# A change to a kernel

A Trainium2 kernel in Tile. Each change is traced through the code before it is run; then its result is given, and at the end why.

## The inputs

From the reference program:

~~~python
D_MODEL = 1024
BATCH = 1
SEQ = 256
DEPTH = 1
ATTN_HEADS = 16
HEAD_DIM = 64
ATTN_WIDTH = ATTN_HEADS * HEAD_DIM
DILATED_PATTERNS = ((128, 1), (512, 4), (2048, 16))
SSD_HEADS = 16
SSD_HEAD_DIM = 64
SSD_WIDTH = SSD_HEADS * SSD_HEAD_DIM
SSD_GROUPS = 2
SSD_HEADS_PER_GROUP = SSD_HEADS // SSD_GROUPS
SSD_STATE = 128
SSD_CHUNK = 128
CONV_WIDTH = 5
XBC_WIDTH = SSD_WIDTH + 2 * SSD_GROUPS * SSD_STATE
MIX_WIDTH = ATTN_WIDTH + SSD_WIDTH
IN_PROJ_WIDTH = 3 * ATTN_WIDTH + SSD_WIDTH + XBC_WIDTH + 2 * SSD_HEADS
N_EXPERTS = 32
TOP_K = 4
EXPERT_FF = 1024
SWIGLU_ALPHA = 1.702
SWIGLU_LIMIT = 7.0
RMS_EPS = 1e-6
N_MOD = 6
kernel_name = 'hybrid_dilated_attn_ssd_moe_block'
~~~

The reference program's inputs, by name, type and shape:

~~~text
x: float32 [1, 256, 1024]
c: float32 [1, 1024]
w_ada: float32 [1, 1024, 6144]
b_ada: float32 [1, 6144]
g_pre_mix: float32 [1, 1024]
g_post_mix: float32 [1, 1024]
w_in: float32 [1, 1024, 5664]
conv_w: float32 [1, 5, 1536]
conv_b: float32 [1, 1536]
dt_bias: float32 [1, 2, 16]
a_log: float32 [1, 2, 16]
d_skip: float32 [1, 16]
g_ssd_norm: float32 [1, 1024]
w_out: float32 [1, 2048, 1024]
g_pre_ffn: float32 [1, 1024]
g_post_ffn: float32 [1, 1024]
w_router: float32 [1, 1024, 32]
b_router: float32 [1, 32]
w_gate_up: float32 [1, 32, 1024, 2048]
b_gate_up: float32 [1, 32, 2048]
w_down: float32 [1, 32, 1024, 1024]
b_down: float32 [1, 32, 1024]
~~~

## The kernel

This version passes the check below. Parts that the changes do not touch are left out, as marked.

~~~python
from contextlib import ExitStack
import numpy as np
import concourse.bass as bass
import concourse.tile as tile
from concourse import mybir
from concourse._compat import with_exitstack
F32 = mybir.dt.float32
F32R = mybir.dt.float32r
BF16 = mybir.dt.bfloat16
I32 = mybir.dt.int32
AF = mybir.ActivationFunctionType
OP = mybir.AluOpType
ET = mybir.EngineType
PSUM = bass.MemoryType.PSUM
P = 128
S = 256
D = 1024
KD = D // P
NE = 32
FF = 1024
HEADS = 16
C = 64
NBLK = S // C
# ... lines 24 to 34 stand in the diff
    p = np.arange(P)
# ... lines 36 to 46 stand in the diff
        e3=(row % 32 == np.arange(NE)[None, :]) & (row < 96),
        blk=row // 32 == np.arange(4)[None, :],
        dist=dist, lnc=np.where(count > 0, np.log(np.maximum(count, 1)), NEG))
    def pack(names):
        return np.ascontiguousarray(np.concatenate([t[n] for n in names], axis=1).astype(np.float32))
    return pack(KEEP), pack(KEEPB), pack(MIXC)
def views(t, sizes):
    o, got = 0, {}
    for n, w in sizes.items():
        got[n] = t[:, o:o + w]
# ... lines 57 to 59 left out
def tile_hybrid_block(
    ctx: ExitStack,
    tc: tile.TileContext,
    x, c, w_ada, b_ada, g_pre_mix, g_post_mix, w_in, conv_w, conv_b, dt_bias, a_log,
    d_skip, g_ssd_norm, w_out, g_pre_ffn, g_post_ffn, w_router, b_router,
    w_gate_up, b_gate_up, w_down, b_down, keep, keepb, mixc, out,
    dbg=None,
):
    nc = tc.nc
    pe, act, dve, pool, sp = nc.tensor, nc.scalar, nc.vector, nc.gpsimd, nc.sync
    ctx.enter_context(tc.manual_schedule())
    out_rows = out[0]
    def tap(name, ap):
        if dbg is not None and name in dbg:
            act.dma_start(dbg[name], ap)
    loads = []
# ... lines 76 to 93 stand in the diff
    W_MOE = len(loads)
    for e in range(NE):
        for k in range(KD):
            add_k(w_gate_up[0, e], k, 1, 0, 2 * FF)
        for k in range(0, KD, 2):
            add_k(w_down[0, e], k, 2, 0, D)
    free, wt, wpool = [], {}, {}
    ring = {"next": 0, "done": 0}
    def consumed(n):
        while ring["done"] < n:
            free.append(wpool[ring["done"]])
            ring["done"] += 1
        while free and ring["next"] < len(loads):
            i, pl = ring["next"], free.pop(0)
            shape, src = loads[i]
            t = pl.tile([P, SLOT], F32, name=f"w{i}", tag="w")
            sp.dma_start(t.rearrange("p (k n) -> p k n", k=shape[1]), src.rearrange("(k p) n -> p k n", p=P))
            wt[i], wpool[i] = t, pl
            ring["next"] += 1
    wa = ctx.enter_context(tc.tile_pool(name="wa", bufs=RING_A, side="right"))
    pers = ctx.enter_context(tc.tile_pool(name="pers", bufs=1))
    free.extend([wa] * RING_A)
# ... lines 116 to 133 stand in the diff
    dve.memset(ones_b, 1.0)
    def rstd_of(dst, ssum):
        dve.tensor_scalar(dst, ssum, 1.0 / D, EPS, op0=OP.mult, op1=OP.add)
        pool.tensor_tensor(out=dst, in0=dst, in1=nhalf, op=OP.pow)
    lg = pers.tile([P, 2, NE], F32, name="lg")
    mask = pers.tile([P, 2, NE], F32, name="mask")
    mask_b = pers.tile([P, 2, NE], BF16, name="mask_b")
    top = pers.tile([P, 2, 8], F32, name="top")
    mix_pools = ExitStack()
    mx = mix_pools.enter_context(tc.tile_pool(name="mx", bufs=1))
    mp = mix_pools.enter_context(tc.tile_pool(name="mp", bufs=1, space=PSUM))
    def ps(tag, bufs):
        return mp.tile([P, 512], F32, name="ps_" + tag, tag=tag, bufs=bufs)
    def big(name):
        return mx.tile([P, 1040], F32, name=name, tag="big", bufs=5)
    def blk(tag):
        return mx.tile([P, S], F32, name="blk_" + tag, tag="blk_" + tag, bufs=KD)
    mcx = mx.tile([P, 768], F32, name="mcx")
    dist, lnc = mcx[:, 0:384], mcx[:, 384:768]
# ... lines 153 to 159 stand in the diff
    part_pools = ExitStack()
    wp = part_pools.enter_context(tc.tile_pool(name="wp", bufs=1))
    in_pools = ExitStack()
    mi = in_pools.enter_context(tc.tile_pool(name="mi", bufs=1))
    hh_ = mi.tile([P, KD, S], F32, name="hh")
    hl_ = mi.tile([P, KD, S], F32, name="hl")
    hh, hl = hh_.bitcast(F32R), hl_.bitcast(F32R)
    cvb = mi.tile([P, 4, S], F32, name="cvb")
    cbm = mi.tile([P, 2, 512], F32, name="cbm")
    mct = mi.tile([P, 384], F32, name="mct")
    le_ones, ones_ge, le_f, ge_f = mct[:, 0:256], mct[:, 128:384], mct[:, 0:128], mct[:, 256:384]
    vec = cvb[:, 0, :].rearrange("p (a n) -> p a n", a=2)
    dtc = mi.tile([P, 4], F32, name="dtc")
    dsk = mx.tile([P, 8], F32, name="dsk")
    wdt = cvb[:, 1, :].rearrange("p (k n) -> p k n", k=KD)
    act.dma_start(xt, x[0].rearrange("(t p) d -> p t d", p=P))
    vo = {}
# ... lines 177 to 209 stand in the diff
    for t in range(2):
        dve.tensor_scalar(xn[:, t, :], xt[:, t, :], tiny[:, 2 + t:3 + t], None, op0=OP.mult)
# ... lines 212 to 228 stand in the diff
            while bg_list:
                try:
                    next(bg_list[0])
                    break
                except StopIteration:
                    bg_list.pop(0)
            else:
# ... lines 236 to 275 stand in the diff
        src = ptx[k // 2][:, (k % 2) * 256:(k % 2) * 256 + 256]
        full = big("hfull")[:, 0:S]
# ... lines 278 to 283 stand in the diff
        act.activation(hi.bitcast(F32R), src, AF.Copy)
        (dve, pool)[a].tensor_sub(lo.bitcast(F32R), src, hi)
        if a:
            consumed(i + 1)
        return hi.bitcast(F32R), lo.bitcast(F32R)
    def mm3(out_ap, a, b, first, last):
        (ah, al), (bh_, bl) = a, b
        for i, (u, v) in enumerate(((ah, bh_), (ah, bl), (al, bh_))):
            pe.matmul(out_ap, u, v, start=first and i == 0, stop=last and i == 2, skip_group_check=True)
    def unit(pj, h, hi, lo, tokens):
        hi3, lo3 = [w.rearrange("p (k n) -> p k n", k=4) for w in (hi, lo)]
        for kk in range(4):
            k = 4 * h + kk
            for i in range(2):
                cs = slice(128 * i, 128 * i + 128)
                a, b = (hi3[:, kk, cs], lo3[:, kk, cs]), (hh[:, k, :], hl[:, k, :])
                if tokens:
                    a, b = (hh[:, k, cs], hl[:, k, cs]), (hi3[:, kk, :], lo3[:, kk, :])
                mm3(pj[:, 256 * i:256 * i + 256], a, b, k == 0 and i == 0, k == KD - 1)
    halo = big("halo").rearrange("p (i n) -> p i n", i=4)
    pool.memset(halo[:, :, 0:2], 0.0)
    pool.memset(halo[:, :, S + 2:S + 4], 0.0)
    def conv_in(pj, n):
        xr = halo[:, 2 * (n % 2):2 * (n % 2) + 2, :]
        act.activation(xr[:, :, 2:S + 2], pj.rearrange("p (i s) -> p i s", i=2), AF.Copy)
        return xr
    def conv_taps(xr, chs):
# ... lines 311 to 317 stand in the diff
        for t in range(1, 5):
            for i in range(2):
# ... lines 320 to 326 stand in the diff
            parts[m] = split(W_IN[order[m // 2]], m % 2)
    ahead(0)
    pdt = ps("pj", 3)
    for k in range(KD):
        mm3(pdt[:, 0:S], (wdr[0][:, k], wdr[1][:, k]),
            (hh[:, k, :], hl[:, k, :]), k == 0, k == KD - 1)
    def softplus_dt():
        u, a_, s_, s2, pp, dd = [flat_v[0:64, S * i:S * i + S] for i in range(6)]
        dve.tensor_scalar(u, pdt[0:64, 0:S], dtc[0:64, 0:1], None, op0=OP.add)
        dve.scalar_tensor_tensor(a_, u, -1.0, u, op0=OP.mult, op1=OP.max)
        act.activation(dtc[32:64, 2:3], dtc[32:64, 1:2], AF.Exp)
        act.activation(a_, a_, AF.Exp, scale=-1.0)
        dve.tensor_scalar(dtc[32:64, 3:4], dtc[32:64, 2:3], -1.0, None, op0=OP.mult)
        dve.tensor_scalar(s2, a_, 2.0, None, op0=OP.add)
# ... lines 341 to 343 left out
        dve.tensor_scalar(pp, s2, 1.0 / 13, None, op0=OP.mult)
        for dgr in (11, 9, 7, 5, 3):
            dve.scalar_tensor_tensor(pp, pp, 1.0 / dgr, s2, op0=OP.add, op1=OP.mult)
        dve.scalar_tensor_tensor(pp, pp, 1.0, s_, op0=OP.add, op1=OP.mult)
        dve.tensor_scalar(u, u, 0.0, None, op0=OP.max)
        dve.scalar_tensor_tensor(pp, pp, 2.0, u, op0=OP.mult, op1=OP.add)
        dve.tensor_scalar(dd, pp, dtc[0:64, 3:4], None, op0=OP.mult)
        return dd
    ddt = mi.tile([P, 2, 96], F32, name="ddt")
    at3 = mi.tile([P, S], BF16, name="at3")
# ... lines 354 to 356 left out
    def cumulate(dd):
        pt = ps("t", 2)
# ... lines 359 to 367 left out
        for i, (t, o, tab, lo, hi) in enumerate(seq):
# ... lines 369 to 400 left out
    BLK = ((0, 256, 0, 0, 0), (256, 128, 1, 0, 128), (384, 128, 0, 1, 0), (512, 256, 1, 1, 0))
    mt = {}
    def ssd_decay(h):
        pb = [ps("bc", 2), ps("bc", 2)]
        for dr in range(2):
# ... lines 406 to 408 left out
            lo = 128 if dr == 0 else 0
            d0 = 0 if dr == 0 else 128
            pe.matmul(pb[dr][:, 0:256], sel_h, at3, start=True, stop=False, skip_group_check=True)
            pe.matmul(pb[dr][:, d0:d0 + 128], kbv["ident"], tab, start=False, stop=True, skip_group_check=True)
            pe.matmul(pb[dr][:, 256:384], sel_h, at3[:, lo:lo + 128], start=True, stop=False, skip_group_check=True)
            pe.matmul(pb[dr][:, 256:384], kbv["ident"], tab, start=False, stop=True, skip_group_check=True)
        ee = big("ee")
        for o, n, t, dr, lo in BLK:
            src = 0 if n == 256 else 256
            act.activation(ee[:, o:o + n], pb[dr][:, src:src + n], AF.Exp, bias=natok[:, t, h + 16 * dr:h + 16 * dr + 1])
        for o, n, t, dr, lo in BLK:
            dve.scalar_tensor_tensor(ee[:, o:o + n], ee[:, o:o + n], ddt[:, t, 16 * dr + h:16 * dr + h + 1],
                                     cbm[:, h // 8, 256 * t + lo:256 * t + lo + n], op0=OP.mult, op1=OP.mult)
        mt[h] = ee
    ysqs, zp, ap = {}, {}, {}
    def ssd_out(j):
        py = ps("t", 2)
        ms = [mt.pop(2 * j), mt.pop(2 * j + 1)]
        for i, b in enumerate((0, 3, 1, 2)):
            o, n, t, dr, lo = BLK[b]
            for q in range(2):
                hd = 2 * j + q
                pe.matmul(py[64 * q:64 * q + 64, lo:lo + n], xtk[:, t, 64 * hd:64 * hd + 64], ms[q][:, o:o + n],
                          start=(i == 0), stop=(i >= 2), tile_position=(0, 64 * q), skip_group_check=True)
        t1 = mx.tile([P, S], F32, name="yt", tag="yt", bufs=2)
        dve.scalar_tensor_tensor(t1, cvx[j], dsk[:, j:j + 1], py[:, 0:S], op0=OP.mult, op1=OP.add)
        dve.tensor_mul(t1, t1, zT[j])
        ysq = mx.tile([P, S], F32, name="ysq", tag="yt", bufs=2)
        act.activation(ysq, t1, AF.Square, scale=0.5)
        zh, zl = blk("z"), blk("c")
        act.activation(zh.bitcast(F32R), t1, AF.Copy, scale=ghalf[:, j:j + 1])
# ... lines 440 to 451 stand in the diff
                xs_tok(t, hf)
            yield
        for j in range(9):
            if j < 8:
                ssd_decay(2 * j)
                yield
                ssd_decay(2 * j + 1)
            if j > 0:
                ysqs[j - 1] = ssd_out(j - 1)
# ... lines 461 to 466 left out
    def att_scores(j):
        pair = [ps("bc", 2), ps("bc", 2)]
        for t in range(2):
            for q in range(2):
                lo = 64 * q
                pe.matmul(pair[q][:, 256 * t:256 * t + 256], qT[j][lo:lo + 64, 128 * t:128 * t + 128],
                          kT[j][lo:lo + 64, :], start=True, stop=True)
        pr = []
        scs = big("sc")
        for q in range(2):
            h = 2 * j + q
            tb = mx.tile([P, 384], F32, name="tb", tag="tb", bufs=2)
            dve.scalar_tensor_tensor(tb, dist, -slopes[h], lnc, op0=OP.mult, op1=OP.add)
            sc = scs[:, 512 * q:512 * q + 512].rearrange("p (t k) -> p t k", t=2)
            st = mx.tile([P, 8], F32, name="st", tag="st", bufs=4)
# ... lines 482 to 487 left out
            for t in range(2):
                act.activation(sc[:, t, :], sc[:, t, :], AF.Exp, bias=st[:, 2 + t:3 + t],
                               accum_out=st[:, 4 + t:5 + t])
# ... lines 491 to 537 left out
    def evac(n, pj):
        c0 = order[n]
        v3 = pj.rearrange("p (i s) -> p i s", i=2)
        if c0 >= 4096:
# ... lines 542 to 544 left out
            cc = conv_taps(xr, (ch, ch + 1))
# ... lines 546 to 569 left out
        else:
            j = c0 // 128
            for i in range(2):
                qT[j + i] = blk("q")
                dve.tensor_scalar(qT[j + i], v3[:, i], 0.125, None, op0=OP.mult)
            yield
    after = {}
# ... lines 577 to 580 left out
    for n, c0 in enumerate(order):
        if n == 2:
            bg_list.append(cumulate(dd))
# ... lines 584 to 586 left out
        if n == 7:
            bg_list.append(ssd_bg())
        if n == 14:
            bg_list.append(att_bg())
        pj = ps("pj", 3)
        for h in range(2):
            hi, lo = parts.pop(2 * n + h)
            follow(n - 2 if h else n - 1)
            ahead(2 * n + h + 2)
            if n == 0 and h == 0:
                dd = softplus_dt()
            unit(pj, h, hi, lo, 2048 <= c0 < 3072)
# ... lines 599 to 655 stand in the diff
    while bg_list:
# ... lines 657 to 671 stand in the diff
    def norm_of(o, t):
        dve.tensor_add(tiny[:, o + 4 + t:o + 5 + t], tiny[:, o + 2 * t:o + 1 + 2 * t], tiny[:, o + 1 + 2 * t:o + 2 + 2 * t])
        rstd_of(tiny[:, o + 4 + t:o + 5 + t], tiny[:, o + 4 + t:o + 5 + t])
        return tiny[:, o + 4 + t:o + 5 + t]
    junk = vt[:, 0, 0:512]
    rs2 = []
    def residual(t, acc):
# ... lines 679 to 707 stand in the diff
        dve.match_replace(out=mask[:, t, :], in_to_replace=top[:, t, :], in_values=lg[:, t, :], imm_value=-3.0e38)
        dve.tensor_tensor(mask[:, t, :], mask[:, t, :], lg[:, t, :], op=OP.not_equal)
        dve.tensor_copy(mask_b[:, t, :], mask[:, t, :])
# ... lines 711 to 721 stand in the diff
    mix_pools.close()
    wc = ctx.enter_context(tc.tile_pool(name="wc", bufs=RING_C, side="right"))
    free.extend([wc] * RING_C)
    consumed(0)
    mo = ctx.enter_context(tc.tile_pool(name="mo", bufs=1))
    mq = ctx.enter_context(tc.tile_pool(name="mq", bufs=1, space=PSUM))
    def pq(tag, bufs):
        return mq.tile([P, 512], F32, name="pq_" + tag, tag=tag, bufs=bufs)
    rank = mo.tile([P, 2, NE], F32, name="rank")
    cnt = mo.tile([1, NE], I32, name="cnt")
    prk = pq("m", 2).rearrange("p (a n) -> p a n", n=NE)
# ... lines 733 to 737 left out
    dve.scalar_tensor_tensor(rank, mask, -FAR, prk[:, 0:2, :], op0=OP.mult, op1=OP.add)
    def gather(e0, n, lo, cs, tag):
        sel = mo.tile([P, 2, n, cs], F32, name="sel", tag="sel", bufs=2)
        for i in range(n):
            for t in range(2):
                dve.tensor_scalar(sel[:, t, i, :], slots[:, lo:lo + cs], rank[:, t, e0 + i:e0 + i + 1], rs2[t],
                                  op0=OP.is_equal, op1=OP.mult)
        w = n * cs
        xg = mo.tile([P, KD, w], F32, name="xg", tag=tag, bufs=2 if tag == "xg" else 1)
        kn = min(KD, 512 // w)
        for q in range(KD // kn):
            p = pq("m", 2)
            for i in range(kn):
                k = q * kn + i
                for t in range(2):
                    pe.matmul(p[:, w * i:w * i + w], res[:, t, k * 128:(k + 1) * 128],
                              sel[:, t].rearrange("p n c -> p (n c)"), start=(t == 0), stop=(t == 1))
            for i in range(kn):
# ... lines 756 to 767 stand in the diff
    for t in range(2):
        dve.tensor_scalar(st2[:, t, 0:1], top[:, t, 0:1], -1.0, None, op0=OP.mult)
        act.activation(comb[:, t, :], lg[:, t, :], AF.Exp, bias=st2[:, t, 0:1])
        dve.scalar_tensor_tensor(comb[:, t, :], comb[:, t, :], 1.0, mask[:, t, :], op0=OP.mult, op1=OP.mult,
                                 accum_out=st2[:, t, 1:2])
    dve.reciprocal(st2[:, :, 2], st2[:, :, 1])
    for t in range(2):
        dve.tensor_scalar(comb[:, t, :], comb[:, t, :], st2[:, t, 2:3], None, op0=OP.mult)
    tap("comb", comb)
    bd = mo.tile([NE, D], F32, name="bd", tag="xg", bufs=2)
    act.dma_start(bd, b_down[0])
    oacc = [[mq.tile([P, 512], F32, name=f"o{t}{hf}", tag=f"o{2 * t + hf}") for hf in range(2)] for t in range(2)]
    def start_out():
        combT = mo.tile([NE, S], F32, name="combT", tag="sg")
        p = pq("m", 2)
        for t in range(2):
            pe.transpose(p[0:NE, 128 * t:128 * t + 128], comb[:, t, :], ident)
        act.activation(combT, p[0:NE, 0:S], AF.Copy)
        for t in range(2):
            for hf in range(2):
                pe.matmul(oacc[t][hf], combT[:, 128 * t:128 * t + 128], bd[:, 512 * hf:512 * hf + 512],
                          start=True, stop=False, skip_group_check=True)
    def gate_up(e, xg, c0, cs):
        pg, pu = pq("g", 1), pq("u", 1)
        nt, w = P // cs, FF // (P // cs)
        for k in range(KD):
            wk = wt[W_MOE + 12 * e + k]
            for dst, off in ((pg, 0), (pu, FF)):
                for q in range(nt):
                    o = off + w * q
                    pe.matmul(dst[cs * q:cs * q + cs, 0:w], xg[:, k, c0:c0 + cs], wk[:, o:o + w],
                              start=(k == 0), stop=False, tile_position=(0, cs * q), skip_group_check=True)
        for i in range(3):
            for dst, off in ((pg, 0), (pu, FF)):
                for q in range(nt):
                    b, o = divmod(off + w * q, 512)
                    pe.matmul(dst[cs * q:cs * q + cs, 0:w],
                              kbv["ident"][:, 32 * b + e:32 * b + e + 1].to_broadcast([P, cs]), bias3[:, i, o:o + w],
                              start=False, stop=(i == 2), tile_position=(0, cs * q), skip_group_check=True)
        return pg[:, 0:w], pu[:, 0:w]
    def glu(pg, pu, u, cs):
        w = FF // (P // cs)
        g = mo.tile([P, 512], F32, name="g", tag="g")[:, 0:w]
        s = mo.tile([P, 512], F32, name="sg", tag="sg")[:, 0:w]
        u = u[:, 0:w]
        dve.tensor_scalar(g, pg, 7.0, None, op0=OP.min)
        act.activation(s, g, AF.Sigmoid, scale=1.702)
        dve.tensor_scalar(u, pu, 7.0, -7.0, op0=OP.min, op1=OP.max)
        dve.scalar_tensor_tensor(u, u, 1.0, g, op0=OP.add, op1=OP.mult)
        dve.tensor_mul(u, u, s)
    def down_scatter(e, u, lo, cs):
# ... lines 819 to 836 left out
        else:
            for q in range(nt):
                if q % 2:
                    act.activation(sT[:, q], p[:, 0:S], AF.Copy, scale=kv["blk"][:, q:q + 1])
                else:
                    dve.tensor_scalar(sT[:, q], p[:, 0:S], kv["blk"][:, q:q + 1], None, op0=OP.mult)
        py = pq("g", 1)
        for k in range(KD):
            wk = wt[W_MOE + 12 * e + 8 + k // 2]
            for q in range(nt):
                o = 1024 * (k % 2) + w * q
                pe.matmul(py[cs * q:cs * q + cs, 0:w], a4[:, k % nj, k // nj, :], wk[:, o:o + w],
                          start=(k == 0), stop=(k == KD - 1), tile_position=(0, cs * q), skip_group_check=True)
        y = mo.tile([P, 512], F32, name="y", tag="y")
        dve.tensor_copy(y[:, 0:w], py[:, 0:w])
        for t in range(2):
            for q in range(nt):
                hf, o = divmod(w * q, 512)
                ts_ = slice(128 * t, 128 * t + 128)
                if nt == 2:
                    pe.matmul(oacc[t][hf], sT[64 * q:64 * q + 64, 0, ts_], y[64 * q:64 * q + 64, :],
                              start=False, stop=False, tile_position=(64 * q, 0), skip_group_check=True)
                else:
                    pe.matmul(oacc[t][hf][:, o:o + w], sT[:, q, ts_], y[:, 0:w], start=False, stop=False,
                              skip_group_check=True)
    engines = [ET.PE, ET.Activation, ET.DVE]
    def either(n, lim, f):
        with tc.If(n > lim) as big_one:
            f(64)
        with big_one.Else():
            f(32)
    MORE = ((64, 32), (96, 64), (160, 64), (224, 32))
    def more(n, f):
        with tc.If(n > C):
            for i, (lo, cs) in enumerate(MORE):
# ... lines 872 to 897 stand in the diff
            act.activation(jk, oacc[t][hf], AF.Square, accum_out=tiny[:, 4 + 2 * t + hf:5 + 2 * t + hf])
        rs = norm_of(4, t)
        for hf, sl in enumerate(halves):
            fo = mo.tile([P, 512], F32, name="fo", tag="gu"[hf])
            dve.scalar_tensor_tensor(fo, oacc[t][hf], rs, gbf[:, sl], op0=OP.mult, op1=OP.mult)
            dve.tensor_add(res[:, t, sl], fo, res[:, t, sl])
            sp.dma_start(out_rows[128 * t:128 * t + 128, sl], res[:, t, sl])
_INS = ['x', 'c', 'w_ada', 'b_ada', 'g_pre_mix', 'g_post_mix', 'w_in', 'conv_w', 'conv_b', 'dt_bias', 'a_log',
        'd_skip', 'g_ssd_norm', 'w_out', 'g_pre_ffn', 'g_post_ffn', 'w_router', 'b_router',
        'w_gate_up', 'b_gate_up', 'w_down', 'b_down']
_OUTS = [((1, 256, 1024), 'float32')]
def kernel(**inputs):
# ... lines 910 to 914 left out
    inputs = dict(inputs)
    inputs['keep'], inputs['keepb'], inputs['mixc'] = make_consts()
    nc = _bacc.Bacc("TRN2", target_bir_lowering=False, num_devices=1)
    arrays, args = {}, []
    for name in _INS + ['keep', 'keepb', 'mixc']:
        a = _np.ascontiguousarray(inputs[name])
        arrays[f"in_{name}_dram"] = a
        args.append(nc.dram_tensor(f"in_{name}_dram", a.shape, _mybir.dt.from_np(a.dtype), kind="ExternalInput").ap())
    for i, (shape, dtype) in enumerate(_OUTS):
        dt = _mybir.dt.from_np(_np.dtype(dtype))
        args.append(nc.dram_tensor(f"out_{i}_dram", shape, dt, kind="ExternalOutput").ap())
# ... lines 926 to 930 left out
~~~

## The check

Each version is built for the chip and then run in the instruction-level simulator with its race detector on. The run must end, and the outputs must be finite and agree with the reference within bounds. A version can fail by a data race, a semaphore race, a deadlock, NaN or inf, wrong values, a read of memory that it has not written, or a refusal by the build. The simulator fills memory that was never written with NaN and refuses most reads of bytes that still belong to an earlier tile. Tile gives a tile its slot at its first write; tiles of one tag take their slots in the order in which the code first writes them, while other ready work may be reordered; a deadlock over slots is found when the kernel is built. The race detector takes semaphore waits and drains, with what follows from them, as order. Queue order serves between TensorE's matmuls and transposes, except in the row-tile case below; on another engine it does not order a compute instruction's write after an earlier compute instruction's read, whatever the distance. It also counts as data races, when nothing orders them, two engines on one PSUM bank and 32-partition quadrant, reads included; two matmuls from different row tiles of one tiling mode into one bank and quadrant; and two Pool instructions in which different Q7 cores both read or both write the same 16 partitions, the cores being counted from each operand's start partition. A wait on an engine's compute instruction covers its earlier compute instructions. Most reads of SBUF or PSUM bytes last written under another tensor's name are refused, padding included.

## Change 1, to the kernel above

~~~diff
--- before.py
+++ after.py
@@ -24,11 +24,12 @@
 EPS = 1e-6
 SLOT = 2048
 RING_A = 7
-RING_B = 6
+RING_B = 3
 RING_C = 6
+ADA_AT = 6
 FAR = 4096.0
 NEG = -1e30
-KEEP = dict(ident=128, slots=S, ones=128, pick=128, blk=4)
+KEEP = dict(ident=128, slots=S, ones=128, blk=4)
 KEEPB = dict(lt=128, e3=NE, ident=128, up=128, low=128)
 MIXC = dict(le=128, ones=128, ge=128, dist=384, lnc=384)
 def make_consts():
@@ -36,11 +37,9 @@
     rel = np.arange(384)[None, :] - 128 - p[:, None]
     dist = np.abs(rel).astype(np.float64)
     count = (dist <= 64) * 1 + (rel % 4 == 0) * 1 + (rel % 16 == 0) * 1
-    pick = np.zeros((P, P))
-    pick[0::32] = 1.0
     row, colm = p[:, None], p[None, :]
     t = dict(
-        ident=np.eye(P), ones=np.ones((P, P)), pick=pick,
+        ident=np.eye(P), ones=np.ones((P, P)),
         slots=np.broadcast_to(np.arange(S)[None, :] - FAR, (P, S)),
         lt=row < colm, le=row <= colm, ge=row >= colm,
         up=np.where(row <= colm, 0.0, NEG), low=np.where(row >= colm, 0.0, NEG),
@@ -76,18 +75,17 @@
     def add_k(mat, k0, nk, c0, ncol):
         loads.append(([P, nk, ncol], mat[k0 * P:(k0 + nk) * P, c0:c0 + ncol]))
         return len(loads) - 1
-    W_ADA = [0] * 3
-    def add_ada(g):
-        W_ADA[g] = len(loads)
-        for k in range(KD):
-            add_k(w_ada[0], k, 1, g * 2048, 2048)
-    add_ada(0)
-    W_IN = {}
-    for c0 in (5120, 5376, 4096, 3072, 0, 1024, 2048):
-        for cc in ([c0] if c0 > 5000 else range(c0, c0 + 1024, 256)):
-            W_IN[cc] = add_k(w_in[0], 0, KD, cc, 256)
-    add_ada(1)
-    add_ada(2)
+    W_ADA = [add_k(w_ada[0], k, 1, 0, 2048) for k in range(KD)]
+    order = [5120, 5376] + [b + o for b in (4096, 3072, 0, 1024, 2048) for o in range(0, 1024, 256)]
+    W_IN, W_MOD = {}, []
+    def add_mod():
+        W_MOD.append(add_k(w_ada[0], 0, KD, 2048 + 256 * len(W_MOD), 256))
+    for n, c0 in enumerate(order):
+        W_IN[c0] = add_k(w_in[0], 0, KD, c0, 256)
+        if n > ADA_AT:
+            add_mod()
+    while len(W_MOD) < 16:
+        add_mod()
     W_OUT = {}
     for k in (8, 10, 12, 14, 0, 2, 4, 6):
         W_OUT[k] = add_k(w_out[0], k, 2, 0, D)
@@ -116,18 +114,18 @@
     consumed(0)
     kc = pers.tile([P, sum(KEEP.values())], F32, name="kc")
     kv = views(kc, KEEP)
-    ident, slots, pick = kv["ident"], kv["slots"], kv["pick"]
+    ident, slots = kv["ident"], kv["slots"]
     xt = pers.tile([P, 2, D], F32, name="xt")
-    colv = pers.tile([P, 160], F32, name="colv")
+    colv = pers.tile([P, 168], F32, name="colv")
     kb = pers.tile([P, sum(KEEPB.values())], BF16, name="kb")
     kbv = views(kb, KEEPB)
     ones_b = pers.tile([P, P], BF16, name="ones_b")
     bias3 = pers.tile([P, 3, 512], BF16, name="bias3")
     wr = pers.tile([P, KD, NE], F32, name="wr")
     clog = pers.tile([P, NE], F32, name="clog")
-    prow = pers.tile([P, 512], F32, name="prow")
     tiny = pers.tile([P, 24], F32, name="tiny")
-    modT = pers.tile([P, 32], F32, name="modT")
+    modT = pers.tile([P, 48], F32, name="modT")
+    gp = pers.tile([P, 16], F32, name="gp")
     g1 = pers.tile([P, 16], F32, name="g1")
     nhalf = tiny[:, 23:24]
     dve.memset(nhalf, -0.5)
@@ -153,7 +151,6 @@
     qT, kT, zT, cvx = {}, {}, {}, {}
     vt = mx.tile([P, 2, D], F32, name="vt")
     xtk = mx.tile([P, 2, D], F32, name="xtk")
-    gbm = mx.tile([P, D], F32, name="gbm")
     ssq = mx.tile([P, 2], F32, name="ssq")
     flat_v = vt.rearrange("p t d -> p (t d)")
     bgu = flat_v[:, 0:512]
@@ -177,33 +174,36 @@
     r = 0
     dve.memset(vec, 0.0)
     for nm, src, n in (("c", c[0], 8), ("gpm", g_pre_mix[0], 8), ("bada", b_ada[0], 48),
-                       ("gpf", g_pre_ffn[0], 8), ("cb", conv_b[0], 12), ("gsn", g_ssd_norm[0], 8)):
+                       ("gpf", g_pre_ffn[0], 8), ("cb", conv_b[0], 12), ("gsn", g_ssd_norm[0], 8),
+                       ("gqm", g_post_mix[0], 8), ("gqf", g_post_ffn[0], 8)):
         act.dma_start(vec[r:r + n, 0, :], src.rearrange("(n q) -> n q", q=128))
         vo[nm] = r
         r += n
     act.dma_start(ident, keep[:, 0:P])
     act.dma_start(vec[0:60, 1, :], conv_w[0].rearrange("t (n q) -> (t n) q", q=128))
     dve.memset(dtc, 1.0)
-    sp.dma_start(wdt, w_in[0, :, 5632:5664].rearrange("(k p) n -> p k n", p=P))
-    for half in range(2):
-        sp.dma_start(dtc[32 * half:32 * half + 32, 0:1], dt_bias[0].rearrange("d (h o) -> (d h) o", o=1))
-    sp.dma_start(dtc[32:64, 1:2], a_log[0].rearrange("d (h o) -> (d h) o", o=1))
-    sp.dma_start(kc[:, P:], keep[:, P:])
-    sp.dma_start(mct, mixc[:, 0:384])
     kb_f = flat_v[:, 512:512 + sum(KEEPB.values())]
-    sp.dma_start(kb_f, keepb)
-    sp.dma_start(mcx, mixc[:, 384:1152])
-    for half in range(2):
-        sp.dma_start(dsk[64 * half:64 * half + 64, :],
-                     bass.AP(tensor=d_skip.tensor, offset=d_skip.offset + half, ap=[[0, 64], [2, 8]]))
-    sp.dma_start(wr, w_router[0].rearrange("(k p) e -> p k e", p=P))
-    sp.dma_start(clog, bass.AP(tensor=b_router.tensor, offset=b_router.offset, ap=[[0, P], [1, NE]]))
-    for q in range(4):
-        sp.dma_start(bgu[32 * q:32 * q + 32, :], b_gate_up[0][:, 512 * q:512 * q + 512])
+    def loads_dt():
+        sp.dma_start(wdt, w_in[0, :, 5632:5664].rearrange("(k p) n -> p k n", p=P))
+        for half in range(2):
+            sp.dma_start(dtc[32 * half:32 * half + 32, 0:1], dt_bias[0].rearrange("d (h o) -> (d h) o", o=1))
+        sp.dma_start(dtc[32:64, 1:2], a_log[0].rearrange("d (h o) -> (d h) o", o=1))
+    def loads_late():
+        sp.dma_start(kc[:, P:], keep[:, P:])
+        sp.dma_start(mct, mixc[:, 0:384])
+        sp.dma_start(kb_f, keepb)
+        sp.dma_start(mcx, mixc[:, 384:1152])
+        for half in range(2):
+            sp.dma_start(dsk[64 * half:64 * half + 64, :],
+                         bass.AP(tensor=d_skip.tensor, offset=d_skip.offset + half, ap=[[0, 64], [2, 8]]))
+        sp.dma_start(wr, w_router[0].rearrange("(k p) e -> p k e", p=P))
+        sp.dma_start(clog, bass.AP(tensor=b_router.tensor, offset=b_router.offset, ap=[[0, P], [1, NE]]))
+        for q in range(4):
+            sp.dma_start(bgu[32 * q:32 * q + 32, :], b_gate_up[0][:, 512 * q:512 * q + 512])
     def col(nm, j):
         return colv[:, vo[nm] + j:vo[nm] + j + 1]
     for t in range(2):
-        act.activation(gbm, xt[:, t, :], AF.Square, accum_out=tiny[:, t:t + 1])
+        act.activation(vt[:, t, :], xt[:, t, :], AF.Square, accum_out=tiny[:, t:t + 1])
     for t in range(2):
         rstd_of(tiny[:, 2 + t:3 + t], tiny[:, t:t + 1])
     xn = xtk
@@ -212,17 +212,19 @@
     pv = ps("t", 2)
     pe.transpose(pv[:, 0:128], vec[:, 0, :], ident)
     pe.transpose(pv[:, 128:188], vec[0:60, 1, :], ident[0:60, 0:60])
-    dve.tensor_copy(colv[:, 0:92], pv[:, 0:92])
-    dve.tensor_copy(colv[:, 92:152], pv[:, 128:188])
+    dve.tensor_copy(colv[:, 0:108], pv[:, 0:108])
+    dve.tensor_copy(colv[:, 108:168], pv[:, 128:188])
     ghalf = mx.tile([P, KD], F32, name="ghalf")
     dve.tensor_scalar(ghalf, colv[:, vo["gsn"]:vo["gsn"] + 8], 0.5, None, op0=OP.mult)
     csT = mx.tile([P, KD], F32, name="csT")
     act.activation(csT, colv[:, 0:8], AF.Silu)
-    dve.tensor_copy(kb, kb_f)
-    for i in range(3):
-        pool.tensor_copy(bias3[:, i, :], bgu)
-        if i < 2:
-            pool.tensor_sub(bgu, bgu, bias3[:, i, :])
+    def bias_parts():
+        dve.tensor_copy(kb, kb_f)
+        for i in range(3):
+            pool.tensor_copy(bias3[:, i, :], bgu)
+            if i < 2:
+                pool.tensor_sub(bgu, bgu, bias3[:, i, :])
+    pssq = mp.tile([P, 512], F32, name="pssq", tag="ssq", bufs=1)
     bg_list = []
     def bg(n=1):
         for _ in range(n):
@@ -236,40 +238,44 @@
                 return
     def part(pl=None, bufs=3):
         return [(pl or wp).tile([P, 1024], F32, name="w" + n, tag="w" + n, bufs=bufs) for n in "hl"]
-    def ada(g):
+    def ada():
         pa = ps("pj", 3)
         for k in range(KD):
-            w = wt[W_ADA[g] + k]
+            w = wt[W_ADA[k]]
             for q in range(4):
                 pe.matmul(pa[32 * q:32 * q + 32, :], csT[:, k:k + 1].to_broadcast([P, 32]), w[:, 512 * q:512 * q + 512],
                           start=(k == 0), stop=(k == KD - 1), tile_position=(0, 32 * q))
-            consumed(W_ADA[g] + k + 1)
-            if k % 3 == 2:
-                bg()
+            consumed(W_ADA[k] + 1)
+            if k == 1:
+                loads_dt()
+        loads_late()
         ar = big("ar")[:, 0:512]
         act.activation(ar, pa, AF.Copy)
-        return ar
-    def ada_cols(ar, lo, hi, dst, boff):
         pt = ps("t", 2)
         for j in range(4):
             pe.transpose(pt[:, 128 * j:128 * j + 128], ar[:, 128 * j:128 * j + 128], ident)
-        n = hi - lo
-        src = pt.rearrange("p (j q r) -> p q j r", j=4, q=4)[:, lo:hi, :, 0]
-        b = colv[:, vo["bada"] + boff:vo["bada"] + boff + 4 * n].rearrange("p (q j) -> p q j", q=n)
-        dve.tensor_add(dst.rearrange("p (q j) -> p q j", q=n), src, b)
-    wd = part()
-    dt_b = wdt[:, :, None, :].to_broadcast([P, KD, 4, 32])
-    act.activation(wd[0].bitcast(F32R).rearrange("p (k r n) -> p k r n", k=KD, r=4), dt_b, AF.Copy)
-    dve.tensor_sub(wd[1].bitcast(F32R).rearrange("p (k r n) -> p k r n", k=KD, r=4), dt_b,
-                   wd[0].rearrange("p (k r n) -> p k r n", k=KD, r=4))
-    wdr = [w.bitcast(F32R).rearrange("p (k m) -> p k m", k=KD) for w in wd]
+        dve.tensor_add(modT[:, 0:16].rearrange("p (q j) -> p q j", q=4),
+                       pt.rearrange("p (j q r) -> p q j r", j=4, q=4)[:, :, :, 0],
+                       colv[:, vo["bada"]:vo["bada"] + 16].rearrange("p (q j) -> p q j", q=4))
+    def mod_tile(i):
+        w = wt[W_MOD[i]].rearrange("p (k n) -> p k n", k=KD)
+        acc = mx.tile([P, S], F32, name="macc", tag="macc", bufs=2)
+        eng = dve
+        eng.tensor_scalar(acc, w[:, 0, :], csT[:, 0:1], None, op0=OP.mult)
+        for k in range(1, KD):
+            eng.scalar_tensor_tensor(acc, w[:, k, :], csT[:, k:k + 1], acc, op0=OP.mult, op1=OP.add)
+        consumed(W_MOD[i] + 1)
+        return acc
+    def mod_sum(i, acc):
+        for b in range(2):
+            pe.matmul(pssq[:, 8 + 2 * i + b:9 + 2 * i + b], acc[:, 128 * b:128 * b + 128], kv["ones"][:, 0:1],
+                      start=(i == 0 and b == 0), stop=True, skip_group_check=True)
     ptx = [ps("bc", 2), ps("bc", 2), ps("pj", 3), ps("pj", 3)]
     for k in range(KD):
         for t in range(2):
             o = (k % 2) * 256 + t * 128
             pe.transpose(ptx[k // 2][:, o:o + 128], xn[:, t, k * 128:(k + 1) * 128], ident)
-    ar0 = ada(0)
-    ada_cols(ar0, 0, 4, modT[:, 0:16], 0)
+    ada()
     dve.scalar_tensor_tensor(g1[:, 0:8], modT[:, 8:16], 1.0, colv[:, vo["gpm"]:vo["gpm"] + 8],
                              op0=OP.add, op1=OP.mult)
     for k in range(KD):
@@ -278,6 +284,13 @@
         act.activation(full, src, AF.Identity, bias=modT[:, k:k + 1], scale=g1[:, k:k + 1])
         dve.tensor_copy(hh[:, k, :], full)
         dve.tensor_sub(hl[:, k, :], full, hh_[:, k, :])
+    wd = part()
+    dt_b = wdt[:, :, None, :].to_broadcast([P, KD, 4, 32])
+    act.activation(wd[0].bitcast(F32R).rearrange("p (k r n) -> p k r n", k=KD, r=4), dt_b, AF.Copy)
+    dve.tensor_sub(wd[1].bitcast(F32R).rearrange("p (k r n) -> p k r n", k=KD, r=4), dt_b,
+                   wd[0].rearrange("p (k r n) -> p k r n", k=KD, r=4))
+    wdr = [w.bitcast(F32R).rearrange("p (k m) -> p k m", k=KD) for w in wd]
+    bias_parts()
     def split(i, a, pl=None, bufs=3):
         src = wt[i][:, 1024 * a:1024 * a + 1024]
         hi, lo = part(pl, bufs)
@@ -311,7 +324,7 @@
         ctmp = big("ctmp")
         cc = [[ctmp[:, 512 * i + 256 * a:512 * i + 256 * a + 256] for a in range(2)] for i in range(2)]
         def wcol(t, i):
-            o = 92 + t * 12 + chs[i]
+            o = 108 + t * 12 + chs[i]
             return colv[:, o:o + 1]
         for i in range(2):
             act.activation(cc[i][0], xr[:, i, 0:S], AF.Identity, bias=col("cb", chs[i]), scale=wcol(0, i))
@@ -320,7 +333,6 @@
                 dve.scalar_tensor_tensor(cc[i][t % 2], xr[:, i, t:t + S], wcol(t, i), cc[i][1 - t % 2],
                                          op0=OP.mult, op1=OP.add)
         return [c[0] for c in cc]
-    order = [5120, 5376] + [b + o for b in (4096, 3072, 0, 1024, 2048) for o in range(0, 1024, 256)]
     parts = {}
     def ahead(m):
         if m < 2 * len(order):
@@ -440,12 +452,11 @@
         dve.scalar_tensor_tensor(zl.bitcast(F32R), t1, ghalf[:, j:j + 1], zh, op0=OP.mult, op1=OP.subtract)
         zp[j] = zh.bitcast(F32R), zl.bitcast(F32R)
         return ysq
-    pssq = mp.tile([P, 512], F32, name="pssq", tag="ssq", bufs=1)
     def ssd_sum(j):
         y = ysqs.pop(j)
         for t in range(2):
             pe.matmul(pssq[:, t:t + 1], y[:, 128 * t:128 * t + 128], kv["ones"][:, 0:1],
-                      start=(j == 0 and t == 0), stop=(j == 7), skip_group_check=True)
+                      start=False, stop=(j == 7), skip_group_check=True)
     def ssd_bg():
         for hf in range(2):
             for t in range(2):
@@ -599,57 +610,60 @@
             if h:
                 follow(n - 1)
             bg()
+        if n >= ADA_AT:
+            if n > ADA_AT:
+                mod_sum(n - ADA_AT - 1, macc)
+            macc = mod_tile(n - ADA_AT)
         after[n] = evac(n, pj)
     follow(n)
     in_pools.close()
-    ws = part_pools.enter_context(tc.tile_pool(name="ws", bufs=1))
-    brow, grow = xtk[:, 0, 0:512], xtk[:, 0, 512:1024]
-    pool.memset(xtk[:, 0, :], 0.0)
-    for i in range(2):
-        act.dma_start(grow[32 * i:32 * i + 1, :], g_post_mix[0:1, 512 * i:512 * i + 512])
-        act.dma_start(grow[64 + 32 * i:64 + 32 * i + 1, :], g_post_ffn[0:1, 512 * i:512 * i + 512])
-        act.dma_start(brow[32 * i:32 * i + 1, :], b_ada[0:1, 2048 + 512 * i:2048 + 512 * i + 512])
-        act.dma_start(brow[64 + 32 * i:64 + 32 * i + 1, :], b_ada[0:1, 5120 + 512 * i:5120 + 512 * i + 512])
-    ar1 = ada(1)
-    ada_cols(ar1, 2, 4, modT[:, 16:24], 24)
-    bg()
-    dve.tensor_add(prow[0:64, :], ar1[0:64, :], brow[0:64, :])
-    dve.tensor_mul(prow[0:64, :], prow[0:64, :], grow[0:64, :])
-    ar2 = ada(2)
-    ada_cols(ar2, 0, 2, modT[:, 24:32], 32)
-    bg()
-    dve.tensor_add(prow[64:128, :], ar2[64:128, :], brow[64:128, :])
-    dve.tensor_mul(prow[64:128, :], prow[64:128, :], grow[64:128, :])
-    dve.scalar_tensor_tensor(g1[:, 8:16], modT[:, 24:32], 1.0, colv[:, vo["gpf"]:vo["gpf"] + 8],
-                             op0=OP.add, op1=OP.mult)
-    for i in range(2):
-        pb = ps("pj", 3)
-        pe.matmul(pb, pick[32 * i:32 * i + 32, :], prow[32 * i:32 * i + 32, :], start=True, stop=True)
-        act.activation(gbm[:, 512 * i:512 * i + 512], pb, AF.Copy)
-    pcl = ps("pj", 3)
-    for k in range(KD):
-        pe.matmul(pcl[:, 0:NE], modT[:, 16 + k:17 + k].to_broadcast([P, P]), wr[:, k, :],
-                  start=(k == 0), stop=(k == KD - 1))
-    dve.tensor_add(clog, clog, pcl[:, 0:NE])
+    wb = ctx.enter_context(tc.tile_pool(name="wb", bufs=RING_B, side="right"))
+    free.extend([wb] * RING_B)
+    consumed(0)
+    mod_sum(15, macc)
+    m_gate, m_shift, m_scale, m_gf = [modT[:, 16 + 8 * i:24 + 8 * i] for i in range(4)]
+    dve.tensor_add(modT[:, 16:48], pssq[:, 8:40], colv[:, vo["bada"] + 16:vo["bada"] + 48])
+    dve.tensor_copy(ssq, pssq[:, 0:2])
+    dve.tensor_mul(gp[:, 0:8], m_gate, colv[:, vo["gqm"]:vo["gqm"] + 8])
+    dve.tensor_mul(gp[:, 8:16], m_gf, colv[:, vo["gqf"]:vo["gqf"] + 8])
+    dve.scalar_tensor_tensor(g1[:, 8:16], m_scale, 1.0, colv[:, vo["gpf"]:vo["gpf"] + 8], op0=OP.add, op1=OP.mult)
+    def to_rows(gcol, diag, dst, bank):
+        d3 = diag.rearrange("p (k n) -> p k n", k=KD)
+        pool.tensor_tensor(out=d3, in0=ident[:, None, :].to_broadcast([P, KD, P]),
+                           in1=gcol[:, :, None].to_broadcast([P, KD, P]), op=OP.mult)
+        for hf in range(2):
+            pb = bank()
+            pe.matmul(pb, kv["ones"], diag[:, 512 * hf:512 * hf + 512], start=True, stop=True)
+            act.activation(dst[:, 512 * hf:512 * hf + 512], pb, AF.Copy)
+    def rest_of_mod():
+        pcl = ps("t", 2)
+        for k in range(KD):
+            pe.matmul(pcl[:, 0:NE], m_shift[:, k:k + 1].to_broadcast([P, P]), wr[:, k, :],
+                      start=(k == 0), stop=(k == KD - 1))
+        dve.tensor_add(clog, clog, pcl[:, 0:NE])
+        pool.tensor_tensor(out=wr, in0=wr, in1=g1[:, 8:16][:, :, None].to_broadcast([P, KD, NE]), op=OP.mult)
+        gbm = big("gbm")[:, 0:D]
+        to_rows(gp[:, 0:8], big("diag")[:, 0:D], gbm, lambda: ps("t", 2))
+        return gbm
     mixs = xtk
-    dve.tensor_copy(ssq, pssq[:, 0:2])
     for t in range(2):
         rstd_of(ssq[:, t:t + 1], ssq[:, t:t + 1])
     res = xt
     def out_half(acc, k, t, ab, w):
         for hf, to in enumerate(acc):
             mm3(to, [v[:, 128 * t:128 * t + 128] for v in ab], [v[:, 512 * hf:512 * hf + 512] for v in w], k == 0, k == 7)
-    def out_parts(k, *where):
-        return split(W_OUT[k - k % 2], k % 2, *where)
+    def out_parts(k):
+        return split(W_OUT[k - k % 2], k % 2)
     half_a = [[ps("pj", 3), ps("pj", 3)], [ps("pj", 3), ps("ssq", 1)]]
     zw = {k: out_parts(8 + k) for k in range(2)}
-    aw = {}
     for k in range(KD):
         for t in range(2):
             out_half(half_a[t], k, t, zp[k], zw[k])
+            bg()
         if k + 2 < KD:
             zw[k + 2] = out_parts(10 + k)
-        bg()
+        if k == 1:
+            gbm = rest_of_mod()
     for t in range(2):
         for hf in range(2):
             dve.tensor_scalar(mixs[:, t, 512 * hf:512 * hf + 512], half_a[t][hf], ssq[:, t:t + 1], None, op0=OP.mult)
@@ -657,15 +671,15 @@
         bg()
     acc = [[ps("pj", 3), ps("pj", 3)], [ps("pj", 3), ps("ssq", 1)]]
     aw = {k: out_parts(k) for k in range(2)}
-    for k in range(2, 5):
-        aw[k] = out_parts(k, ws)
-    for k in range(2):
+    for k in range(5):
         for t in range(2):
             out_half(acc[t], k, t, ap[k], aw[k])
+        aw[k + 2] = out_parts(k + 2)
     for k in range(5, KD):
-        aw[k] = out_parts(k)
+        if k not in aw:
+            aw[k] = out_parts(k)
     def mix_tile(t):
-        for k in range(2, KD):
+        for k in range(5, KD):
             out_half(acc[t], k, t, ap[k], aw[k])
         return acc[t]
     halves = [slice(0, 512), slice(512, 1024)]
@@ -679,29 +693,30 @@
         for hf, sl in enumerate(halves):
             dve.tensor_add(mixs[:, t, sl], acc[hf], mixs[:, t, sl])
             act.activation(junk, mixs[:, t, sl], AF.Square, accum_out=tiny[:, 4 + 2 * t + hf:5 + 2 * t + hf])
-        rs = norm_of(4, t)
+        dve.tensor_add(tiny[:, 8 + t:9 + t], tiny[:, 4 + 2 * t:5 + 2 * t], tiny[:, 5 + 2 * t:6 + 2 * t])
+        rs = tiny[:, 8 + t:9 + t]
+        rstd_of(rs, rs)
+        for sl in halves:
+            dve.tensor_mul(mixs[:, t, sl], mixs[:, t, sl], gbm[:, sl])
         for hf, sl in enumerate(halves):
-            dve.scalar_tensor_tensor(mixs[:, t, sl], mixs[:, t, sl], rs, gbm[:, sl], op0=OP.mult, op1=OP.mult)
-            dve.tensor_add(res[:, t, sl], res[:, t, sl], mixs[:, t, sl])
+            dve.scalar_tensor_tensor(res[:, t, sl], mixs[:, t, sl], rs, res[:, t, sl], op0=OP.mult, op1=OP.add)
             act.activation(junk, res[:, t, sl], AF.Square, accum_out=tiny[:, 10 + 2 * t + hf:11 + 2 * t + hf])
-        rs2.append(norm_of(10, t))
     def route(t):
-        h2 = []
+        pl = ps("t", 2)
         for b in range(2):
             p = ps("bc", 2)
             for i in range(4):
                 k = 4 * b + i
                 pe.transpose(p[:, 128 * i:128 * i + 128], res[:, t, 128 * k:128 * k + 128], ident)
-            s = big("h2")[:, 0:512].rearrange("p (k n) -> p k n", k=4)
+            s = big("h2")[:, 0:512]
             if b == 0:
-                dve.tensor_mul(s, p.rearrange("p (k n) -> p k n", k=4), g1[:, 8:12][:, :, None].to_broadcast([P, 4, 128]))
+                dve.tensor_copy(s, p)
             else:
-                for i in range(4):
-                    act.activation(s[:, i, :], p[:, 128 * i:128 * i + 128], AF.Copy, scale=g1[:, 12 + i:13 + i])
-            h2.append(s)
-        pl = ps("t", 2)
-        for k in range(KD):
-            pe.matmul(pl[:, 0:NE], h2[k // 4][:, k % 4, :], wr[:, k, :], start=(k == 0), stop=(k == KD - 1))
+                act.activation(s, p, AF.Copy)
+            for i in range(4):
+                k = 4 * b + i
+                pe.matmul(pl[:, 0:NE], s[:, 128 * i:128 * i + 128], wr[:, k, :], start=(k == 0), stop=(k == KD - 1))
+        rs2.append(norm_of(10, t))
         dve.scalar_tensor_tensor(lg[:, t, :], pl[:, 0:NE], rs2[t], clog, op0=OP.mult, op1=OP.add)
         dve.max(out=top[:, t, :], in_=lg[:, t, :])
         dve.memset(top[:, t, 4:8], 3.0e38)
@@ -711,11 +726,11 @@
     residual(0, mix_tile(0))
     acc1 = mix_tile(1)
     part_pools.close()
-    wb = ctx.enter_context(tc.tile_pool(name="wb", bufs=RING_B, side="right"))
-    free.extend([wb] * RING_B)
+    wb2 = ctx.enter_context(tc.tile_pool(name="wb2", bufs=3, side="right"))
+    free.extend([wb2] * 3)
     consumed(W_MOE)
+    residual(1, acc1)
     route(0)
-    residual(1, acc1)
     route(1)
     tap("res1", res)
     tap("lg", lg)
@@ -756,12 +771,12 @@
                 k = q * kn + i
                 if i % 2:
                     act.activation(xg[:, k, :], p[:, w * i:w * i + w], AF.Identity,
-                                   bias=modT[:, 16 + k:17 + k], scale=g1[:, 8 + k:9 + k])
+                                   bias=m_shift[:, k:k + 1], scale=g1[:, 8 + k:9 + k])
                 else:
                     dve.tensor_scalar(xg[:, k, :], p[:, w * i:w * i + w], g1[:, 8 + k:9 + k],
-                                      modT[:, 16 + k:17 + k], op0=OP.mult, op1=OP.add)
+                                      m_shift[:, k:k + 1], op0=OP.mult, op1=OP.add)
         return xg
-    nxt = gather(0, 2, 0, C, "xg")
+    nxt = gather(0, 1, 0, C, "xg")
     dve.tensor_copy(cnt, prk[0:1, 2, :])
     comb = mo.tile([P, 2, NE], F32, name="comb")
     st2 = mo.tile([P, 2, 4], F32, name="st2")
@@ -872,26 +887,23 @@
                 with tc.If(n > lo):
                     f(i, lo, cs)
     for e in range(NE):
-        if e % 2 == 0:
+        if e == 0 or e % 2:
             xg = nxt
         n = nc.values_load(cnt[0:1, e:e + 1], engines=engines, min_val=0, max_val=S)
         u = mo.tile([P, 512], F32, name="u", tag="u")
         ux = [mo.tile([P, FF * cs // P], F32, name=f"ux{i}", tag=f"ux{i}") for i, (lo, cs) in enumerate(MORE)]
-        either(n, 32, lambda cs: glu(*gate_up(e, xg, C * (e % 2), cs), u, cs))
+        either(n, 32, lambda cs: glu(*gate_up(e, xg, C * (e > 0 and e % 2 == 0), cs), u, cs))
         more(n, lambda i, lo, cs: glu(*gate_up(e, gather(e, 1, lo, cs, "xgx"), 0, cs), ux[i], cs))
         consumed(W_MOE + 12 * e + 8)
         if e == 0:
             start_out()
-        if e % 2 == 0 and e + 2 < NE:
-            nxt = gather(e + 2, 2, 0, C, "xg")
+        if e % 2 == 0 and e + 1 < NE:
+            nxt = gather(e + 1, min(2, NE - 1 - e), 0, C, "xg")
         either(n, 32, lambda cs: down_scatter(e, u, 0, cs))
         more(n, lambda i, lo, cs: down_scatter(e, ux[i], lo, cs))
         consumed(W_MOE + 12 * e + 12)
     gbf = mo.tile([P, D], F32, name="gbf", tag="xg", bufs=2)
-    for i in range(2):
-        p = pq("m", 2)
-        pe.matmul(p, pick[64 + 32 * i:96 + 32 * i, :], prow[64 + 32 * i:96 + 32 * i, :], start=True, stop=True)
-        act.activation(gbf[:, 512 * i:512 * i + 512], p, AF.Copy)
+    to_rows(gp[:, 8:16], mo.tile([P, D], F32, name="diag", tag="xg", bufs=2), gbf, lambda: pq("m", 2))
     for t in range(2):
         for hf in range(2):
             jk = mo.tile([P, 512], F32, name="jk", tag="sg")
~~~

### Trace

1. Hunks in order.
- Constants: `RING_B` 6→3, `ADA_AT = 6`, `pick` dropped from `KEEP` and `make_consts`.
- Load list: 8 `W_ADA` tiles, 16 `W_MOD` tiles of 256 columns interleaved with `W_IN`.
- `pers`: `colv` 168, `modT` 48, `gp` new, `prow` gone; `gbm` loses its own tile in `mx`.
- `vec` gains `gqm`, `gqf`; sp loads move into `loads_dt`, `loads_late`; the Square output goes to `vt`.
- `colv` offsets 92→108; `bias_parts`; `pssq` (tag `ssq`) declared earlier.
- `ada()` single; `mod_tile`, `mod_sum` new; `wd` block moved after `hh`.
- `ssd_sum` loses `start`.
- Projection loop calls `mod_sum`/`mod_tile`; pool `wb` opens earlier; `to_rows`, `rest_of_mod`; `ssq` copy moved up.
- `aw` parts all from `wp`; `residual`, `route` rewritten; `wb2`; gather pairing shifted; `gbf` from `to_rows`.

2. Load order against consumption order. `order` has 2+5·4 = 22 entries, n = 0..21. `add_mod` runs for n = 7..21, 15 times, and the `while` adds the 16th. Indices: ADA 0–7, IN0..IN7 = 8–15, MOD0 = 16, IN8 = 17, MOD1 = 18, so IN(n) = 2n+1 for n≥7 and MOD(i) = 16+2i up to 44, MOD15 = 45. At trip n, h=1, `ahead(2n+3)` splits the second half of IN(n+1) and calls `consumed(i + 1)`; then `mod_tile(n-6)`.
- n=6: IN7 (15) → done 16; MOD0 (16) → done 17.
- n=7: IN8 (17), MOD1 (18).
- n=13: IN14 (29), MOD7 (30).
- n=20: IN21 (43), MOD14 (44).
- n=21: `ahead` is past 44; MOD15 (45).
Can `consumed` free a ring slot whose reader comes later? The reads are in index order, so no. With 7 slots the needed tile is always issued.

3. `vec` rows: 8+8+48+8+12+8+8+8 = 108 ≤ 128; `colv` 108+60 = 168; `wcol` maximum 108+48+11 = 167. `gqm` = 92, `gqf` = 100. Consistent.

4. Moved loads. `loads_dt` runs at k==1 of `ada`, and `wd` reads `wdt` after `ada()`. `dve.memset(dtc, 1.0)` precedes it. The Square writes all of `vt`; `kb_f` and `bgu` are loaded in `loads_late`, afterwards, and Tile orders the write-after-write. `bias_parts()` reads them before `softplus_dt` overwrites `flat_v[0:64, 0:1536]` at n=0. `kv["ones"]`, `mct`, `mcx`, `dsk`, `wr`, `clog` have their printed first readers after `ada()`.

5. Modulation columns. `mod_sum(i)` sums `acc` over partitions into column 8+2i+b, partition p, which is w_ada column 2048+128(2i+b)+p. So `modT[:, 16+c]` pairs with `bada+16+c`. The old code took `brow` from 2048 (gate), bias offset 24 for shift, 32 for scale, 5120 for the ffn gate; `m_gate, m_shift, m_scale, m_gf` at 16, 24, 32, 40 match. `mod_sum(0..14)` run at n=7..21, `mod_sum(15)` after the loop. Tag `macc` has 2 slots and each `acc` is read one trip later.

6. Written-bits of `pssq`. The Trainium skill, PSUM — Partial Sum Buffer, states that a first matmul clears the bits of its whole bank on the quadrants it writes, and that later groups in disjoint columns then overwrite on their first write. The only `start` is `mod_sum(0)`, b=0, on all 128 partitions, at the end of trip 7. Could `ssd_sum(0)` come earlier and be wiped? `ssd_bg` is appended at n==7. It yields twice in the `hf` loop and at least once more at j=0 before any `ssd_out`. The printed loop has one `bg()` per h, two per trip, so `ssd_out(0)` is not reached in trip 7. Lines 577–580 and 584–586 are left out. Columns 0:2 then overwrite at j=0 and add afterwards. Matmuls complete in program order on TensorE.

7. The moved read. Old code ran `dve.tensor_copy(ssq, pssq[:, 0:2])` after two `ada` calls (two `bg()` each, k=2 and 5) and two explicit `bg()`: six more steps. Now it follows the loop directly. Is `ssd_sum(7)` emitted by then? Steps available: trips 7..21, 15·2 = 30. Steps needed with one yield at the end of each j: 2 for `xs_tok`, 2 each for j=0..7 (16), and j=8 plus the tail, about 20 to 21. `bg` serves only `bg_list[0]`, so `ssd_bg` precedes `att_bg`. Leftovers of `cumulate` had trips 2..6, ten steps. The margin is about nine steps. Lines 461–466, with the `ssd_sum` call, are left out. The six removed steps then served `att_bg`; `while bg_list` still drains it before `ap[k]` is used.

8. SBUF at the earlier `wb`. `wb` is 3·8 KiB = 24 KiB, opened after `in_pools.close()`, which frees `mi`: `hh`+`hl` 16 KiB, `cvb` 4, `cbm` 4, `mct` 1.5, `ddt` 0.75, `at3` 0.5, at least 26.75 KiB. The old `ws` held 2·3·4 = 24 KiB at this point. `wb2` (24 KiB) follows the close of `wp` (24 KiB). `mx` loses 4 KiB and gains 2; `pers` loses about 2.4 KiB. The total does not grow. Rings: 7+3+3+6 = 19 as before.

9. Tag `wh`/`wl`, 3 slots. `zw`: parts 0, 1, then k+2 after k's matmuls; at most 3 live. `aw`: loop k=0..4 writes aw[2..6], each after aw[k]'s readers. Then aw[7] is written with aw[5], aw[6] live; it takes aw[4]'s slot, whose readers are all emitted. `mix_tile` reads 5, 6, 7. `start` at k==0, `stop` at k==7 hold. No cycle.

10. Tag `big`, 5 slots. `gbm` stays live until `residual(1)`, leaving four. `diag` is written before `gbm` and dies after two matmuls. `halo` is dead after the convolutions. `scs` and whatever lines 491–537 (left out) allocate share the four. `route` holds one `h2` at a time. PSUM in `mp`: bc 2, pj 3, t 2, ssq 1 = 8 banks; `rest_of_mod` uses tag `t` while `half_a` holds pj and ssq. All `pssq` readers precede the first write of `ps("ssq", 1)`. If `att_bg` holds a `t` tile across a yield, `pcl` and each `pb` are read immediately, so one slot suffices.

11. `to_rows`. d3[p,k,n] = ident[p,n]·g[p,k]; ones-transposed times it gives g[n,k] at column 128k+n on every partition. All Pool operands are SBUF, starting at partition 0, so each core keeps its own 16 partitions. The Pool scaling of `wr` follows the `pcl` matmuls that need unscaled `wr`; Tile orders that across engines. `route` now uses raw `res` with scaled `wr`: same product.

12. `tiny`. `residual(t)` uses 4..7, 8+t, and 10+2t+hf; `norm_of(10, t)` writes 14+t from 10+2t. `residual(1)` before `route(0)` touches 6, 7, 9, 12, 13, not 10, 11. `res = mixs·gbm·rs + res` equals the old form. In `route`, `pl` accumulates in tag `t` while transposes go to `bc`, another bank.

13. Gather pairing. e=0: n=1, c0=0, then `gather(1, 2)`. e=1: c0=0; e=2: c0=64, then `gather(3, 2)`. e=30: `gather(31, 1)`; e=31: c0=0. With w=64, kn=8, one PSUM tile of 512 columns. Tag `xg`, 2 slots: first gather and `bd`; `gather(1)` follows `start_out()` and needs one slot, freed by `bd`. At the end `diag` and `gbf` take both slots after expert 31's gate-up.

14. Weighing. No printed line gives a fault. The riskiest new access is `dve.tensor_copy(ssq, pssq[:, 0:2])` with `start=False` in `ssd_sum`. It is closed by `start=(i == 0 and b == 0)` at trip 7 and by 30 background steps against about 21. The residual risks lie in unprinted lines: a short sum (wrong values), then slot pressure on `big`. The forecast is a pass.

Verdict before the run: it passes the check (chance of passing: 69 in 100).

### Result

The version passed the check.

## Why change 1 passed

A near version read memory that it had not written, or went out of bounds:

~~~text
RuntimeError: Attempt to read data for sbuf tensor cvb_113 (id: 35) accessed memory that's uninitialized
~~~

From that version to this one:

~~~diff
--- before.py
+++ after.py
@@ -271,10 +271,4 @@
             pe.matmul(pssq[:, 8 + 2 * i + b:9 + 2 * i + b], acc[:, 128 * b:128 * b + 128], kv["ones"][:, 0:1],
                       start=(i == 0 and b == 0), stop=True, skip_group_check=True)
-    wd = part()
-    dt_b = wdt[:, :, None, :].to_broadcast([P, KD, 4, 32])
-    act.activation(wd[0].bitcast(F32R).rearrange("p (k r n) -> p k r n", k=KD, r=4), dt_b, AF.Copy)
-    dve.tensor_sub(wd[1].bitcast(F32R).rearrange("p (k r n) -> p k r n", k=KD, r=4), dt_b,
-                   wd[0].rearrange("p (k r n) -> p k r n", k=KD, r=4))
-    wdr = [w.bitcast(F32R).rearrange("p (k m) -> p k m", k=KD) for w in wd]
     ptx = [ps("bc", 2), ps("bc", 2), ps("pj", 3), ps("pj", 3)]
     for k in range(KD):
@@ -291,4 +285,10 @@
         dve.tensor_copy(hh[:, k, :], full)
         dve.tensor_sub(hl[:, k, :], full, hh_[:, k, :])
+    wd = part()
+    dt_b = wdt[:, :, None, :].to_broadcast([P, KD, 4, 32])
+    act.activation(wd[0].bitcast(F32R).rearrange("p (k r n) -> p k r n", k=KD, r=4), dt_b, AF.Copy)
+    dve.tensor_sub(wd[1].bitcast(F32R).rearrange("p (k r n) -> p k r n", k=KD, r=4), dt_b,
+                   wd[0].rearrange("p (k r n) -> p k r n", k=KD, r=4))
+    wdr = [w.bitcast(F32R).rearrange("p (k m) -> p k m", k=KD) for w in wd]
     bias_parts()
     def split(i, a, pl=None, bufs=3):
~~~

The easiest place to break was the deferred load of `wdt = cvb[:, 1, :]`. The change moves `sp.dma_start(wdt, w_in[0, :, 5632:5664]...)` into `loads_dt()`, which is traced only inside `ada()` at `if k == 1:`. No other printed line writes `cvb[:, 1, :]` before that; `dve.memset(vec, 0.0)` covers `cvb[:, 0, :]` only.

The deciding rule comes from the code and the message: Tile orders an instruction after the conflicting writes traced before it, so a reader placed above the load that first writes its bytes reads unwritten bytes, and the simulator refuses most such reads.

The near version kept the `wd = part()` block above `ptx`, ahead of the call `ada()`. There `act.activation(wd[0]..., dt_b, AF.Copy)` reads `dt_b`, a broadcast of `wdt`, before `loads_dt()` is called. The message names `cvb_113` as uninitialized; it names no instruction, so this activation is the likely reader, with the `dve.tensor_sub` on `dt_b` next. In the original kernel the block stood in the same early place, protected by the `wdt` load being traced at top level before it.

The passing version puts the block after the `hh`/`hl` loop, hence after `ada()`, so the DMA precedes both reads. The same placement protects `bias_parts()`, whose `kb_f` and `bgu` come from `loads_late()`. A run on the chip: not run.

The trace in hindsight. Step 4 decided it: "`wd` reads `wdt` after `ada()`", though step 14 ranked the `ssq` copy as riskier. Step 10's "`route` holds one `h2` at a time" holds in traced order: each call allocates two, `b` = 0 and 1, but the four matmuls that read the first are traced before the second is written. Step 13 has no support for "freed by `bd`": the first gather's readers, the `gate_up` matmuls of expert 0, are traced before `start_out()`, so `gather(1, 2, ...)` need not wait for the slot of `bd`. Steps 6, 7 and 10 rested on left-out lines (`follow`, the tail of `ssd_bg`, `att_bg`); step 7's "about 20 to 21" was a guess. The pass settles, in the build and the simulator, that `ssd_sum` falls between `mod_sum(0)` and the `ssq` copy, that `big` does not deadlock, and that SBUF fits.

To carry over. When a change wraps DMA loads in helper functions called later, list each destination view (here `wdt`, a slice of `cvb`) and check that its first reader is traced after the call site, not after the definition.
